# A change to a kernel

A Trainium2 kernel in Tile for eight cores. Each change is traced through the code before it is run; then its result is given, and at the end why.

## The inputs

From the reference program:

~~~python
D_MODEL = 2048
BATCH = 1
SEQ = 256
DEPTH = 2
N_MIXERS = 2
HEAD_DIM = 128
N_QK_HEADS = D_MODEL // HEAD_DIM
N_V_HEADS = 2 * N_QK_HEADS
QK_DIM = N_QK_HEADS * HEAD_DIM
V_DIM = N_V_HEADS * HEAD_DIM
GDN_CONV_DIM = 2 * QK_DIM + V_DIM
GDN_PROJ_DIM = GDN_CONV_DIM + V_DIM + 4 * N_V_HEADS
SHORT_CONV_WIDTH = 5
CHUNK = 64
CONF_WIDTH = 31
FFN_HIDDEN = (8 * D_MODEL + 3 * 256 - 1) // (3 * 256) * 256
N_GDN_LAYERS = (DEPTH + 1) // 2
N_CONF_LAYERS = DEPTH // 2
RMS_EPS = 1e-6
LN_EPS = 1e-5
L2_EPS = 1e-6
kernel_name = "hybrid_gdn_conformer_encoder"
_drawn_inputs = setup_float32
def setup_float32(seed: int = 0) -> dict:
    key = jax.random.key(0)
    ks = iter(jax.random.split(key, 32))
    f32 = jnp.float32
    nrm = lambda shape, s: jax.random.normal(next(ks), shape, f32) * s
    D = D_MODEL
    dt = jnp.exp(jax.random.uniform(next(ks), (N_GDN_LAYERS, 2, N_V_HEADS), f32,
                                    float(np.log(1e-3)), float(np.log(1e-1))))
    return {
        "x": nrm((BATCH, SEQ, D), 1.0),
        "c": nrm((BATCH, D), 1.0),
        "ada_w": nrm((DEPTH, D, 6 * D), 0.5 * D ** -0.5),
        "ada_b": nrm((DEPTH, 6 * D), 0.02),
        "norm_w": 1.0 + nrm((DEPTH, 4, D), 0.1),
        "gdn_in_w": nrm((N_GDN_LAYERS, D, GDN_PROJ_DIM), D ** -0.5),
        "gdn_conv_w": nrm((N_GDN_LAYERS, SHORT_CONV_WIDTH, GDN_CONV_DIM), SHORT_CONV_WIDTH ** -0.5),
        "gdn_A_log": jnp.log(jax.random.uniform(next(ks), (N_GDN_LAYERS, 2, N_V_HEADS), f32, 1.0, 16.0)),
        "gdn_dt_bias": dt + jnp.log(-jnp.expm1(-dt)),
        "gdn_norm_w": 1.0 + nrm((N_GDN_LAYERS, HEAD_DIM), 0.1),
        "gdn_out_w": nrm((N_GDN_LAYERS, V_DIM, D), V_DIM ** -0.5),
        "cf_pw1_w": nrm((N_CONF_LAYERS, D, 2 * D), D ** -0.5),
        "cf_pw1_b": nrm((N_CONF_LAYERS, 2 * D), 0.02),
        "cf_dw_w": nrm((N_CONF_LAYERS, CONF_WIDTH, D), CONF_WIDTH ** -0.5),
        "cf_dw_b": nrm((N_CONF_LAYERS, D), 0.02),
        "cf_ln_w": 1.0 + nrm((N_CONF_LAYERS, D), 0.1),
        "cf_ln_b": nrm((N_CONF_LAYERS, D), 0.02),
        "cf_pw2_w": nrm((N_CONF_LAYERS, D, D), D ** -0.5),
        "cf_pw2_b": nrm((N_CONF_LAYERS, D), 0.02),
        "ffn_in_w": nrm((DEPTH, D, 2 * FFN_HIDDEN), D ** -0.5),
        "ffn_out_w": nrm((DEPTH, FFN_HIDDEN, D), FFN_HIDDEN ** -0.5),
    }
def setup_float32(seed=0):
    import zlib
    import numpy as np
    out = dict(_drawn_inputs(seed))
    spreads = {}
    factors = {'cf_pw1_b': 5.313, 'cf_dw_b': 3.037, 'cf_ln_b': 5.366, 'cf_pw2_b': 3.136}
    for name, (base, spread) in spreads.items():
        noise = np.random.default_rng([zlib.crc32(name.encode()), seed]).standard_normal(out[name].shape)
        drawn = base * np.exp(spread * noise) if base else spread * noise
        out[name] = __import__('jax').numpy.asarray(drawn.astype(out[name].dtype))
    for name, factor in factors.items():
        out[name] = (out[name] * factor).astype(out[name].dtype)
    return out
def setup_inputs():
    return {k: jnp.asarray(v).astype(jnp.bfloat16) for k, v in setup_float32(0).items()}
~~~

## The kernel

This version passes the check below. Parts that the changes do not touch are left out, as marked.

~~~python
import numpy as np
import ml_dtypes
import concourse.bass as bass
from concourse import mybir
BF = mybir.dt.bfloat16
F32 = mybir.dt.float32
ALU = mybir.AluOpType
# ... lines 8 to 13 stand in the diff
    p = np.arange(128)
    d, t = p // 64, p % 64
    c = {}
    same = d[:, None] == d[None, :]
    tj = np.arange(64)
    lv = []
    for s in (1, 2, 4, 8, 16, 32):
# ... lines 21 to 24 left out
        lv.append((f | b).astype(np.float32))
# ... lines 26 to 29 left out
    for h in range(2):
# ... lines 31 to 33 left out
        bfs.append(sel)
    bfs.append(np.ones((128, 128), np.float32))
# ... lines 36 to 53 left out
def kernel(tc, ins, outs):
    nc = tc.nc
    V, S, P, T = nc.vector, nc.scalar, nc.gpsimd, nc.tensor
    pid = nc.sync.partition_id()
    pidv = nc.vector.partition_id()
    pids = nc.scalar.partition_id()
    pidp = nc.gpsimd.partition_id()
    x, c = ins["x"], ins["c"]
    out = outs[0]
# ... lines 63 to 69 stand in the diff
            tc.psum_pool(name="psa", bufs=1) as psa:
        def nosync(later, earlier):
            tc.add_manual_dep(later.ins, earlier.ins.name,
                              mybir.DependencyInfo(mybir.DependencyClass.NoSync, mybir.DependencyReason.DATA), reason="order")
        def pf():
            return psf.tile([128, 512], F32, name="pf", tag="pf")
        def ps(dt=F32):
            return psp.tile([128, 512] if dt == F32 else [128, 1024], dt, name="ps", tag="ps")
# ... lines 78 to 89 stand in the diff
            v = t[:, 0:16 * n].rearrange("p (k c) -> p k c", k=16)
            src = w[:, bass.ds(off, n)].rearrange("(k p) c -> p k c", p=128)
            for hh in range(2):
                wload(v[:, hh * 8:hh * 8 + 8, :], src[:, hh * 8:hh * 8 + 8, :])
            return v
        def load_rows(w, row0, nk, last=128):
            t = wtile()
# ... lines 97 to 101 left out
        c16 = cp.tile([16, 128], BF, name="c16")
        S.dma_start(out=c16[:], in_=c[0].rearrange("(k p) -> k p", p=128))
        cbf = cp.tile([128, cst["bf"].shape[1]], BF, name="cbf")
        S.dma_start(out=cbf[:, 0:128], in_=cbf_d[:, 0:128])
        rows = cp.tile([128, 128], BF, name="rows")
        P.memset(rows[:], 0.0)
        gcw, dww = ins["gdn_conv_w"][0], ins["cf_dw_w"][0]
# ... lines 109 to 115 left out
        dtb = cp.tile([128, 4], BF, name="dtb")
        alg = cp.tile([128, 4], BF, name="alg")
        for d in range(2):
            for tl, nm in ((dtb, "gdn_dt_bias"), (alg, "gdn_A_log")):
                P.dma_start(out=tl[d * 64:d * 64 + 64, :], in_=ins[nm][0, d:d + 1, bass.ds(pidp * 4, 4)].partition_broadcast(64))
        ROW_DW = []
        late_small = []
        for m in range(2):
            late_small.append(P.dma_start(out=rows[r0:r0 + 31, :], in_=dww[:, bass.ds(pidp * 256 + m * 128, 128)]))
            ROW_DW.append(r0)
            r0 += 31
        ROWV = {}
        for nm, src, base in (("pa", ins["cf_pw1_b"], 0), ("pg", ins["cf_pw1_b"], 2048), ("db", ins["cf_dw_b"], 0),
                              ("lw", ins["cf_ln_w"], 0), ("lb", ins["cf_ln_b"], 0)):
            late_small.append(P.dma_start(out=rows[r0:r0 + 2, :], in_=src[0, bass.ds(pidp * 256 + base, 256)].rearrange("(m p) -> m p", m=2)))
            ROWV[nm] = r0
            r0 += 2
        late_small.append(P.dma_start(out=rows[r0:r0 + 1, :], in_=ins["gdn_norm_w"][0:1, :]))
        ROWV["gn"] = r0
# ... lines 135 to 142 stand in the diff
        def load_ada(i, v):
# ... lines 144 to 149 stand in the diff
        mh2 = cp.tile([128, 2], F32, name="mh2")
        P.memset(mh2[:], -0.5)
        r0_ = cp.tile([128, 2], F32, name="r0_")
        brow, nwrow = {}, {}
        def load_adarows(i):
            brow[i] = cp.tile([1, 6, 256], BF, name=f"brow{i}", tag="brow")
            nwrow[i] = cp.tile([1, 4, 256], BF, name=f"nwrow{i}", tag="nwrow")
# ... lines 157 to 159 left out
        ident = cbf[:, 0:128]
        sil0 = S.preload_act_table_set("silu_and_others")
        pst = ps(BF)
        T.transpose(pst[:, 0:16], c16[:], ident[0:16, 0:16])
        cond = cp.tile([128, 16], BF, name="cond")
        nosync(S.activation(cond[:], pst[:, 0:16], ACT.Silu), sil0)
        cond32 = cp.tile([128, 16, 32], BF, name="cond32")
        V.tensor_copy(out=cond32[:], in_=cond[:].unsqueeze(2).to_broadcast([128, 16, 32]))
        warm = cp.tile([128, 512], BF, name="warm")
# ... lines 169 to 172 left out
        for a in range(2):
            V.scalar_tensor_tensor(out=xr[:, a, 0:1024], in0=xin[:, a, 0:1024], scalar=1.0, in1=xin[:, a, 0:1024], op0=ALU.mult, op1=ALU.mult, accum_out=ss0[:, a:a + 1])
            last_sq = S.activation(xr[:, a, 1024:2048], xin[:, a, 1024:2048], ACT.Square, accum_out=ss0[:, 2 + a:3 + a])
# ... lines 176 to 180 left out
            V.tensor_scalar(out=xr[:, a, 0:1280], in0=xin[:, a, 0:1280], scalar1=r0_[:, a:a + 1], scalar2=None, op0=ALU.mult)
            last_x = S.activation(xr[:, a, 1280:2048], xin[:, a, 1280:2048], ACT.Copy, scale=r0_[:, a:a + 1])
        cf = cp.tile([128, cst["f32"].shape[1]], F32, name="cf")
# ... lines 184 to 187 left out
        ones_bf = cbf[:, 896:1024]
# ... lines 189 to 201 left out
        gw = ins["gdn_in_w"][0]
        gt = {}
        wba_t = wtile()
# ... lines 205 to 208 left out
        gt["k"] = load_cols(gw, 2048 + pid * 256)
        gt["v0"] = load_cols(gw, 4096 + pid * 512)
        gt["v1"] = load_cols(gw, 4096 + pid * 512 + 256)
        gt["q"] = load_cols(gw, pid * 256)
        gt["z0"] = load_cols(gw, 8192 + pid * 512)
# ... lines 214 to 219 stand in the diff
        nosync(S.dma_start(out=cf[:], in_=cf_d[:, :]), last_x)
        mods = {}
        KIND = {0: ("B", 1), 1: ("A", 1), 2: ("G", 1), 3: ("B", 2), 4: ("A", 2), 5: ("G", 2)}
        NW = {1: 0, 2: 1, 4: 2, 5: 3}
        def ada_rows(i, vs, tagn, tiled=True):
            row = cp.tile([1, len(vs), 256], BF, name=f"row{tagn}", tag="row")
            for n, v in enumerate(vs):
                w = ada_tiles[i, v]
                if tiled:
                    pa = psa.tile([128, 512], F32, name="pa", tag="pa")
                    for kk in range(4):
                        for q in range(4):
                            k = kk * 4 + q
                            T.matmul(pa[q * 32:q * 32 + 32, 0:256], lhsT=cond32[:, k, :], rhs=w[:, k, :],
                                     start=(kk == 0), stop=(kk == 3), tile_position=(0, q * 32))
                    av = s2.tile([128, 256], F32, name="av")
                    V.tensor_copy(out=av[:], in_=pa[:, 0:256])
                    pr = psa.tile([128, 512], F32, name="pr", tag="pa")
                    T.matmul(pr[0:1, 0:256], lhsT=s4, rhs=av[:], start=True, stop=True)
                else:
                    pr = ps()
                    for k in range(16):
                        T.matmul(pr[0:1, 0:256], lhsT=cond[:, k:k + 1], rhs=w[:, k, :], start=(k == 0), stop=(k == 15))
                if v in NW:
                    t1 = s2.tile([1, 256], F32, name="t1")
                    V.scalar_tensor_tensor(out=t1[:], in0=pr[0:1, 0:256], scalar=1.0, in1=brow[i][:, v, :], op0=ALU.add, op1=ALU.add)
                    V.tensor_tensor(out=row[:, n, :], in0=t1[:], in1=nwrow[i][:, NW[v], :], op=ALU.mult)
                else:
                    V.tensor_tensor(out=row[:, n, :], in0=pr[0:1, 0:256], in1=brow[i][:, v, :], op=ALU.add)
            vt = cp.tile([8, len(vs), 256], BF, name=f"vt{tagn}", tag="vt")
            with tc.collective(replica_groups=GROUPS, shared_outs=[vt[:]], sems=1) as cc:
                inc = cc.remote_dma_broadcast_einops(
                    vt[:].rearrange("r v c -> r (v c)"), row[:].rearrange("r v c -> r (v c)"),
                    remote_sem=cc.sems[0], repeat="R o f -> S (R o) f")
                cc.wait_inc(cc.sems[0], inc, acquire=[vt[:]])
            return vt
        def ada_bcast(i, vs, vt, after=None):
            for n, v in enumerate(vs):
                pb = psa.tile([128, 512], F32, name="pbm", tag="pa")
                for h in range(2):
                    T.matmul(pb[:, h * 256:h * 256 + 256], lhsT=sel[h], rhs=vt[:, n, :], start=True, stop=True)
                k, b = KIND[v]
                m = cp.tile([128, 512], BF, name=f"mod{k}{b}", tag=f"mod{k}{b}")
# ... lines 263 to 266 left out
        xres = cp.tile([128, 512], F32, name="xres")
        ssx = [cp.tile([128, 4], F32, name=f"ssx{h}") for h in range(2)]
# ... lines 269 to 273 left out
        def gather_h(mk, bias):
            hts, pts = [], []
            for hf in range(2):
                pt = ps()
                for jj in range(2):
                    sl = slice(hf * 256 + jj * 128, hf * 256 + jj * 128 + 128)
                    T.matmul(pt[:, jj * 128:jj * 128 + 128], lhsT=bias[:, sl], rhs=ident, start=(jj == 0), stop=False, skip_group_check=True)
                pts.append(pt)
            for hf in range(2):
                pt = pts[hf]
                hb = mk(hf)
                for jj in range(2):
                    T.matmul(pt[:, jj * 128:jj * 128 + 128], lhsT=hb[:, jj * 128:jj * 128 + 128], rhs=ident, start=False, stop=True, skip_group_check=True)
# ... lines 287 to 292 left out
                hts.append(ht[:].rearrange("c r (j a g p) -> c r j a g p", j=2, a=2, g=4))
            return hts
        def hmov(hts, k):
            hf, g, j = k // 8, (k % 8) // 2, k % 2
            return hts[hf][:, :, j, :, g, :].rearrange("c r a p -> c a r p")
        def boundary(ysend, i, b, nxt=None, extra=None):
            psum = [ps(), ps()]
            pg = ps()
# ... lines 301 to 303 left out
            for hf in range(2):
                yr = g4p.tile([128, 8, 256], BF, name=f"yr{hf}", tag="g4")
# ... lines 306 to 312 left out
                for rr in range(8):
                    T.matmul(o, lhsT=ident, rhs=yr[:, rr, :], start=(rr == 0), stop=(rr == 7 and extra is None))
# ... lines 315 to 324 left out
            mv = s2.tile([128, 4], F32, name="mv")
            V.tensor_copy(out=mv[:, 0:nst], in_=pg[:, 0:nst])
            r1 = s2.tile([128, 1], F32, name="r1")
            P.tensor_tensor(out=r1[:], in0=mv[:, 0:1], in1=mhalf, op=ALU.pow)
# ... lines 329 to 335 left out
            V.scalar_tensor_tensor(out=mw[:, 0:1], in0=mv[:, 2:3], scalar=r1[:], in1=mv[:, 1:2], op0=ALU.mult, op1=ALU.add)
            V.scalar_tensor_tensor(out=mw[:, 1:2], in0=mw[:, 0:1], scalar=r1[:], in1=mv[:, 3:4], op0=ALU.mult, op1=ALU.add)
# ... lines 338 to 345 left out
            hts = gather_h(mk, mods[nxt[0], "B", nxt[1]])
            x_sumsq()
            return hts
        def out_proj(lhsTs, wrow):
            ys = []
            nk = len(lhsTs)
            n = 0
            for hf in range(2):
                y = g4p.tile([128, 2, 4, 256], BF, name=f"ys{hf}", tag="g4")
                for a in range(2):
                    for cb in range(2):
                        p = ps()
                        for k in range(nk):
                            lt = lhsTs[k]
                            kr = lt.shape[0]
                            T.matmul(p[:], lhsT=lt[:, a * 128:a * 128 + 128],
                                     rhs=wrow(k)[0:kr, (hf * 2 + cb) * 512:(hf * 2 + cb) * 512 + 512],
# ... lines 363 to 369 left out
                ys.append(y)
            return ys
        vt0 = ada_rows(0, [1, 0], "0a", tiled=False)
        xT = [s2.tile([128, 8, 256], BF, name=f"hT{hf}") for hf in range(2)]
        for a in range(2):
            for kk in range(2):
                pt = ps(BF)
                for k in range(8):
                    T.transpose(pt[:, k * 128:k * 128 + 128], xr[:, a, (kk * 8 + k) * 128:(kk * 8 + k) * 128 + 128], ident)
# ... lines 379 to 385 left out
        for n in range(2):
            for hh in range(2):
                T.transpose(pab[:, (n * 2 + hh) * 8:(n * 2 + hh) * 8 + 8], vt0[:, n, hh * 128:hh * 128 + 128], ident[0:8, 0:8])
        ab0 = cp.tile([128, 2, 8, 2], F32, name="ab0")
        for n in range(2):
            V.tensor_copy(out=ab0[:, n].rearrange("p r h -> p h r"), in_=pab[:, n * 16:n * 16 + 16].rearrange("p (h r) -> p h r", h=2))
        for k in range(16):
# ... lines 393 to 397 left out
            else:
                S.activation(hx, hx, ACT.Identity, scale=sc, bias=bi)
        def hmov0(k):
            return xT[k // 8][:, k % 8, :]
        pv = ps(BF)
        T.transpose(pv[:, 0:128], rows[:], ident)
        chv = cp.tile([128, 128], F32, name="chv")
        V.tensor_copy(out=chv[:], in_=pv[:, 0:128])
        wba = cp.tile([128, 16, 4, 4], BF, name="wba")
        V.tensor_copy(out=wba[:], in_=wba_full.rearrange("p k (t h) -> p k t h", t=4)[:, :, :, bass.ds(pidv * 4, 4)])
        def build_diag(dst, col):
            n = dst.shape[1]
            for i0 in range(0, n, 4):
                m = min(4, n - i0)
                P.tensor_tensor(out=dst[:, i0:i0 + m], in0=ident.unsqueeze(1).to_broadcast([128, m, 128]),
                                in1=chv[:, col + i0:col + i0 + m].unsqueeze(2).to_broadcast([128, m, 128]), op=ALU.mult)
# ... lines 414 to 418 left out
            dv = g4p.tile([128, 2, 5, 128], BF, name=f"diagv{m2}", tag="g4")
# ... lines 420 to 424 left out
        halves = (slice(0, 8), slice(8, 16))
        dirs = (slice(0, 64), slice(64, 128))
        def flat(ap):
            return ap.rearrange("p u j -> p (u j)")
        pba = ps()
# ... lines 430 to 432 left out
        V.tensor_copy(out=bfm[:], in_=pba[0:16, 0:256])
        pba = ps()
# ... lines 435 to 443 left out
        beta = sp.tile([128, 16], F32, name="beta")
        beta_act = S.activation(beta[:], bav[:, 0].rearrange("p n h -> p (n h)"), ACT.Tanh, scale=0.5)
        V.tensor_scalar(out=beta[:], in0=beta[:], scalar1=0.5, scalar2=0.5, op0=ALU.mult, op1=ALU.add)
        raw = g4p.tile([128, 8, 260], BF, name="raw", tag="raw", bufs=1)
        V.memset(raw[:], 0.0)
        ksil = g2p.tile([128, 2, 256], BF, name="ksil", tag="g2")
        qsil = sp.tile([128, 2, 256], BF, name="qsil")
        vrep = sp.tile([128, 4, 4, 2, 64], BF, name="vrep")
        zs = sp.tile([128, 4, 256], BF, name="zs")
        def proj(wt, m):
            p = pf()
            for k in range(16):
                T.matmul(p[:, 0:256], lhsT=wt[:, k, m * 128:m * 128 + 128], rhs=hmov0(k), start=(k == 0), stop=(k == 15))
            return p
        def conv_one(n, key, wt, m):
            p = proj(wt, m)
            S.copy(out=raw[:, n, 2:258], in_=p[:, 0:256])
            if n < 2 or n >= 4:
                pc_ = ps() if n < 2 else psa.tile([128, 512], F32, name="pcv", tag="pa")
                dg = diag5[:, n] if n < 2 else diagv[n - 4]
                for tap in range(5):
                    T.matmul(pc_[:, 0:256], lhsT=dg[:, tap, :], rhs=raw[:, n, tap:tap + 256], start=(tap == 0), stop=(tap == 4))
                if n < 2:
                    return S.activation(ksil[:, m, :], pc_[:, 0:256], ACT.Silu)
                return S.activation(vrep[:, n - 4], pc_[:, 0:256].rearrange("p (n j) -> p n j", n=4).unsqueeze(2).to_broadcast([128, 4, 2, 64]), ACT.Silu)
            acc = s2.tile([128, 256], F32, name=f"cacc{n % 2}")
            w0 = ROW_CONV[key]
            V.tensor_scalar(out=acc[:], in0=raw[:, n, 0:256], scalar1=chv[:, w0:w0 + 1], scalar2=None, op0=ALU.mult)
            for tap in range(1, 5):
                V.scalar_tensor_tensor(out=acc[:], in0=raw[:, n, tap:tap + 256], scalar=chv[:, w0 + tap:w0 + tap + 1],
                                       in1=acc[:], op0=ALU.mult, op1=ALU.add)
            return S.activation(qsil[:, m, :], acc[:], ACT.Silu)
        for n in range(2):
            last_silu = conv_one(n, ("k", n), gt["k"], n)
# ... lines 478 to 481 left out
        def le(*a, **k):
            r = S.activation(*a, **k)
            nosync(r, tab1)
            le_ops.append(r)
# ... lines 486 to 489 left out
        V.tensor_tensor(out=sx[:], in0=bav[:, 1], in1=dtb[:].unsqueeze(1).to_broadcast([128, 4, 4]), op=ALU.add)
        sxa = sp.tile([128, 4, 4], F32, name="sxa")
        V.scalar_tensor_tensor(out=sxa[:], in0=sx[:], scalar=-1.0, in1=sx[:], op0=ALU.mult, op1=ALU.min)
        le(sxa[:], sxa[:], ACT.Exp)
        le(sxa[:], sxa[:], ACT.Ln, bias=one_c)
        V.scalar_tensor_tensor(out=sx[:], in0=sx[:], scalar=0.0, in1=sxa[:], op0=ALU.max, op1=ALU.add)
        gg = sp.tile([128, 16], F32, name="gg")
        V.scalar_tensor_tensor(out=gg[:].rearrange("p (n h) -> p n h", n=4), in0=sx[:], scalar=-1.0,
                               in1=nA[:].unsqueeze(1).to_broadcast([128, 4, 4]), op0=ALU.mult, op1=ALU.mult)
        gb8 = [vec_b(gg[:, h], 8) for h in halves]
        rs_ = [g2p.tile([128, 8, 64], F32, name=f"rs{h}", tag="g2") for h in range(2)]
        dec = g2p.tile([128, 16, 64], BF, name="dec", tag="g2")
        def decay(dst, tri, rh, h):
            p = ps()
            for d in range(2):
                T.matmul(p[dirs[d], :], lhsT=tri[dirs[d], dirs[d]], rhs=flat(rh[dirs[d]]), start=True, stop=True)
            le(flat(dst[:, halves[h]]), p[:], ACT.Exp)
        for h in range(2):
            V.tensor_tensor(out=rs_[h][:], in0=gb8[h], in1=ms.unsqueeze(1).to_broadcast([128, 8, 64]), op=ALU.mult)
        for h in range(2):
            decay(dec, tri_incl, rs_[h], h)
        sq = g2p.tile([128, 2, 256], BF, name="sq", tag="g2")
        V.tensor_tensor(out=sq[:], in0=ksil[:], in1=ksil[:], op=ALU.mult)
        kr = g2p.tile([128, 2, 4, 2, 64], BF, name="kr", tag="g2")
        rn = g2p.tile([128, 2, 256], BF, name="rn", tag="g2")
        lnt = g2p.tile([128, 512], F32, name="lnt", tag="g2")
        p = ps()
        T.matmul(p[:], lhsT=ones_bf, rhs=sq[:].rearrange("p m t -> p (m t)"), start=True, stop=True)
        rnf = rn[:].rearrange("p m t -> p (m t)")
        le(lnt[:], p[:], ACT.Ln, bias=eps6)
        le(rnf, lnt[:], ACT.Exp, scale=-0.5)
        for rp in range(2):
            V.tensor_tensor(out=kr[:, :, :, rp, :].rearrange("p m n j -> p (m n) j"),
                            in0=rnf.rearrange("p (m j) -> p m j", j=64),
                            in1=ksil[:].rearrange("p m (n j) -> p (m n) j", j=64), op=ALU.mult)
        pc = ps()
# ... lines 526 to 534 left out
        V.tensor_tensor(out=beg[:], in0=beta[:], in1=eg, op=ALU.mult)
        Lc = g2p.tile([128, 16, 64], BF, name="Lc", tag="g2")
        V.tensor_tensor(out=dec[:], in0=dec[:], in1=vec_b(beta[:], 16), op=ALU.mult)
        p = ps()
        for n in range(4):
            for m in range(2):
                T.matmul(p[:, (n * 2 + m) * 64:(n * 2 + m) * 64 + 64], lhsT=kr[:, m, n].rearrange("p r j -> p (r j)"),
                         rhs=kr[:, m, n, 0, :], start=True, stop=True)
        for h in range(2):
            V.tensor_tensor(out=Lc[:, halves[h]].rearrange("p (n b) j -> p n b j", b=2),
                            in0=p[:, h * 256:h * 256 + 256].rearrange("p (n j) -> p n j", n=4).unsqueeze(2).to_broadcast([128, 4, 2, 64]),
                            in1=dec[:, halves[h]].rearrange("p (n b) j -> p n b j", b=2), op=ALU.mult)
        def mlevel(i, eng):
            M = g2p.tile([128, 16, 64], BF, name="Mlev", tag="mlev", bufs=6)
            for h in halves:
                eng.tensor_tensor(out=M[:, h], in0=Lc[:, h], in1=mlev[i].unsqueeze(1).to_broadcast([128, 8, 64]), op=ALU.mult)
            return M
        identb = eyec.unsqueeze(1).to_broadcast([128, 8, 64])
        Ms = [mlevel(0, V), mlevel(1, V)]
        X = g2p.tile([128, 16, 64], BF, name="Xt", tag="g2")
        Y = g2p.tile([128, 16, 64], BF, name="Yt", tag="g2")
        P1 = g2p.tile([128, 16, 64], BF, name="P1t", tag="g2")
        def bmm(p, A, B, h, acc=False):
            for u in range(8):
                for d in range(2):
                    pr = dirs[d]
                    T.matmul(p[pr, u * 64:u * 64 + 64], lhsT=A[pr, h * 8 + u, :], rhs=B[pr, h * 8 + u, :],
                             start=not acc, stop=True, skip_group_check=acc)
        for h in range(2):
            p = ps()
            for u in range(8):
                for d in range(2):
                    T.matmul(p[dirs[d], u * 64:u * 64 + 64], lhsT=Ms[0][dirs[d], h * 8 + u, :], rhs=ident[dirs[d], dirs[d]], start=True, stop=True)
            V.tensor_tensor(out=Y[:, halves[h]], in0=identb, in1=p[:].rearrange("p (u j) -> p u j", u=8), op=ALU.subtract)
            V.tensor_tensor(out=X[:, halves[h]], in0=identb, in1=Ms[0][:, halves[h]], op=ALU.subtract)
        ri_ = [g2p.tile([128, 8, 64], F32, name=f"ri{h}", tag="g2") for h in range(2)]
        decT = g2p.tile([128, 16, 64], BF, name="decT", tag="g2")
        for h in range(2):
            V.tensor_tensor(out=ri_[h][:], in0=gb8[h], in1=mi.unsqueeze(1).to_broadcast([128, 8, 64]), op=ALU.mult)
            decay(decT, tri_strict, ri_[h], h)
        V.tensor_tensor(out=decT[:], in0=decT[:], in1=m_inclT.unsqueeze(1).to_broadcast([128, 16, 64]), op=ALU.mult)
        egd = g2p.tile([128, 16, 64], BF, name="egd", tag="g2")
        V.tensor_tensor(out=egd[:], in0=vec_b(eg, 16), in1=eyec.unsqueeze(1).to_broadcast([128, 16, 64]), op=ALU.mult)
        ktok = g2p.tile([128, 8, 128], BF, name="ktok", tag="g2")
        for hh in range(2):
            p = ps()
            for q in range(4):
                n, m = hh * 2 + q // 2, q % 2
                T.matmul(p[:, q * 128:q * 128 + 128], lhsT=kr[:, m, n].rearrange("p r j -> p (r j)"), rhs=ident, start=True, stop=True)
            S.copy(out=ktok[:, hh * 4:hh * 4 + 4].rearrange("p u d -> p (u d)"), in_=p[:])
        def silu_late(op):
            for l in le_ops:
                nosync(op, l)
            return op
        Ms += [mlevel(i, P) for i in range(2, 6)]
        kbg = g4p.tile([128, 16, 128], BF, name="kbg", tag="g4")
        ktl = g4p.tile([128, 16, 128], BF, name="ktl", tag="g4")
        for dst, sc in ((kbg, beg[:]), (ktl, et)):
            for bb in range(2):
                P.tensor_tensor(out=dst[:].rearrange("p (n b) d -> p n b d", b=2)[:, :, bb], in0=ktok[:],
                                in1=sc.rearrange("p (n b) -> p n b", b=2)[:, :, bb].unsqueeze(2).to_broadcast([128, 8, 128]), op=ALU.mult)
        cdI = [g2p.tile([128, 8, 128], BF, name=f"cdI{d}", tag="mlev", bufs=6) for d in range(2)]
        for d in range(2):
            for j, n in enumerate(((1, 2), (2, 1))[d]):
                last_pool = P.tensor_tensor(out=cdI[d][:, j * 4:j * 4 + 4], in0=ident.unsqueeze(1).to_broadcast([128, 4, 128]),
                                in1=cd[d][:, n * 4:n * 4 + 4].unsqueeze(2).to_broadcast([128, 4, 128]), op=ALU.mult)
        for lev in range(1, 6):
            M = Ms[lev]
            if lev > 1:
                silu_late(conv_one(lev + 2, ("v", lev - 2), gt["v0"] if lev < 4 else gt["v1"], lev % 2))
            for h in range(2):
                p = ps()
                bmm(p, M, Y, h)
                S.activation(flat(P1[:, halves[h]]), p[:], ACT.Copy, scale=-1.0)
            for h in range(2):
                p = ps()
                bmm(p, X, P1, h)
                V.tensor_tensor(out=flat(Y[:, halves[h]]), in0=flat(Y[:, halves[h]]), in1=p[:], op=ALU.add)
                if lev < 5:
                    p2 = ps()
                    if h == 0:
                        T.matmul(p2[:], lhsT=ident, rhs=flat(X[:, halves[h]]), start=True, stop=False, skip_group_check=True)
                    bmm(p2, P1, X, h, acc=(h == 0))
                    if h == 0:
# ... lines 619 to 669 stand in the diff
            def u_mm(s):
                vps[s] = ps()
                for h in range(4):
                    for d in range(2):
                        ch = (s, 3 - s)[d]
                        T.matmul(vps[s][dirs[d], h * 128:h * 128 + 128], lhsT=Y[dirs[d], ch * 4 + h, :],
                                 rhs=vtok[dirs[d], ch * 4 + h], start=(h == 0), stop=(s == 0), skip_group_check=True)
            u_mm(0)
            u_mm(1)
            for s in range(4):
                ch = (s, 3 - s)
                vp = vps[s]
                for hp in range(2):
                    if s > 0:
                        for h in (hp * 2, hp * 2 + 1):
                            for d in range(2):
                                T.matmul(vp[dirs[d], h * 128:h * 128 + 128], lhsT=wT[:, ch[d] * 4 + h, d * 64:d * 64 + 64],
                                         rhs=Sst[d][:, ch[d], h], start=False, stop=True, skip_group_check=True)
                    for d in range(2):
                        pr = dirs[d]
                        dst = vnew[pr, ch[d], hp * 2:hp * 2 + 2].rearrange("p h e -> p (h e)")
                        src_ = vp[pr, hp * 256:hp * 256 + 256]
                        if d == 0:
                            last_vnew = V.tensor_copy(out=dst, in_=src_)
# ... lines 694 to 700 stand in the diff
                                for h in (hp * 2, hp * 2 + 1):
                                    T.matmul(sps[d][:, h * 128:h * 128 + 128], lhsT=cdI[d][:, (s - 1) * 4 + h], rhs=Sst[d][:, ch[d], h],
                                             start=(h == 0), stop=False, skip_group_check=True)
                    for hp in range(2):
                        for h in (hp * 2, hp * 2 + 1):
                            for d in range(2):
                                T.matmul(sps[d][:, h * 128:h * 128 + 128], lhsT=ktl[dirs[d], ch[d] * 4 + h], rhs=vnew[dirs[d], ch[d], h],
                                         start=(h == 0 and s == 0), stop=True, skip_group_check=True)
                        for d in range(2):
                            nx = ch[d] + (1 if d == 0 else -1)
                            dst = Sst[d][:, nx, hp * 2:hp * 2 + 2].rearrange("p h e -> p (h e)")
                            src_ = sps[d][:, hp * 256:hp * 256 + 256]
                            if d == 1:
                                S.copy(out=dst, in_=src_)
                            else:
# ... lines 716 to 721 stand in the diff
        V.tensor_scalar(out=zg[:], in0=zs[:], scalar1=chv[:, ROWV["gn"]:ROWV["gn"] + 1], scalar2=None, op0=ALU.mult)
        og = g2p.tile([128, 4, 256], BF, name="og", tag="g2")
        for hp in range(2):
            p2 = ps()
            for hh in range(2):
                T.matmul(p2[:, hh * 256:hh * 256 + 256], lhsT=ones_bf, rhs=sqq[:, hp, :], start=(hh == 0), stop=False, skip_group_check=True)
            p = ps()
            for hh in range(2):
                h = hp * 2 + hh
                for n in range(4):
                    u = n * 4 + h
                    o = p[:, hh * 256 + n * 64:hh * 256 + n * 64 + 64]
                    T.matmul(o, lhsT=vnew[:, n, h], rhs=AT[:, u], start=True, stop=False)
                    if n > 0:
                        T.matmul(o, lhsT=Sst[0][:, n, h], rhs=qg[0][:, u], start=False, stop=(n == 3))
                    if n < 3:
                        T.matmul(o, lhsT=Sst[1][:, n, h], rhs=qg[1][:, u], start=False, stop=True)
            o2 = g2p.tile([128, 512], BF, name=f"o2{hp}", tag="g2")
            S.activation(o2[:], p[:], ACT.Square)
            T.matmul(p2[:], lhsT=ones_bf, rhs=o2[:], start=False, stop=True, skip_group_check=True)
            ro = g2p.tile([128, 512], F32, name=f"ro{hp}", tag="g2")
            nosync(S.activation(ro[:], p2[:], ACT.Ln, bias=eps_q, scale=1.0 / 128), tab2)
            last_exp = S.activation(ro[:], ro[:], ACT.Exp, scale=-0.5)
            nosync(last_exp, tab2)
            pz = g2p.tile([128, 512], F32, name=f"pz{hp}", tag="g2")
            V.tensor_tensor(out=pz[:], in0=zg[:, hp * 2:hp * 2 + 2].rearrange("p h t -> p (h t)"), in1=p[:], op=ALU.mult)
            V.tensor_tensor(out=og[:, hp * 2:hp * 2 + 2].rearrange("p h t -> p (h t)"), in0=ro[:], in1=pz[:], op=ALU.mult)
        xq = cp.tile([128, 512], BF, name="xq")
# ... lines 750 to 754 left out
        nosync(V.tensor_copy(out=xres[:], in_=xq[:]), last_vnew)
        x_sumsq()
        ys = out_proj([og[:, h, :] for h in range(4)], lambda k: go[k // 2][:, k % 2, :])
        nosync(S.preload_act_table_set("silu_and_others"), last_exp)
        ada_bcast(0, [2, 4, 3, 5], vt, last_exp)
        load_adarows(1)
        def load_ffn(i):
            w = ins["ffn_in_w"][i]
            wr = w.rearrange("(k p) (t c) -> p k t c", p=128, t=2)
            tiles = []
            for k0 in range(0, 16, 3):
                nk = min(3, 16 - k0)
                t = wtile()
                v = t[:, 0:nk * 1408].rearrange("p (k t c) -> p k t c", k=nk, t=2)
                for kk in range(nk):
                    wload(v[:, kk], wr[:, k0 + kk, :, bass.ds(pid * 704, 704)])
                    tiles.append(v[:, kk])
            return tiles
        def load_ffn_out(i):
# ... lines 774 to 788 stand in the diff
                w = 128 if b < 5 else 64
                sg = s2.tile([128, 256], F32, name="sg")
                S.activation(sg[0:w, :], accs[b][0:w, 0:256], ACT.Silu)
                V.tensor_tensor(out=hid[0:w, b, :], in0=sg[0:w, :], in1=accs[b][0:w, 256:512], op=ALU.mult)
# ... lines 793 to 801 stand in the diff
        ada_bcast(1, [1, 0, 2, 4, 3, 5], vt)
        pw = ins["cf_pw1_w"][0]
        wa = load_cols(pw, pid * 256)
        wg = load_cols(pw, 2048 + pid * 256)
        pb2 = cp.tile([8, 256], BF, name="pb2")
        S.dma_start(out=pb2[:], in_=ins["cf_pw2_b"][0].rearrange("(r c) -> r c", r=8))
# ... lines 808 to 815 stand in the diff
        V.tensor_scalar(out=hb_g[:], in0=chv[:, ROWV["pg"]:ROWV["pg"] + 2], scalar1=0.5, scalar2=None, op0=ALU.mult)
        up = sp.tile([128, 2, 286], BF, name="up")
        P.memset(up[:], 0.0)
        for m in range(2):
            pA = ps()
            for t, w in ((0, wa), (1, wg)):
                for k in range(16):
                    T.matmul(pA[:, t * 256:t * 256 + 256], lhsT=w[:, k, m * 128:m * 128 + 128], rhs=hmov(hts, k),
                             start=(k == 0), stop=(k == 15))
            th = s2.tile([128, 256], F32, name="th")
            last_th = S.activation(th[:], pA[:, 256:512], ACT.Tanh, scale=0.5, bias=hb_g[:, m:m + 1])
            V.tensor_scalar(out=th[:], in0=th[:], scalar1=0.5, scalar2=0.5, op0=ALU.mult, op1=ALU.add)
            V.scalar_tensor_tensor(out=up[:, m, 15:271], in0=pA[:, 0:256], scalar=chv[:, ROWV["pa"] + m:ROWV["pa"] + m + 1],
                                   in1=th[:], op0=ALU.add, op1=ALU.mult)
        u1 = g2p.tile([128, 2, 2, 256], BF, name="u1", tag="g2")
        for m in range(2):
            p = ps()
# ... lines 833 to 836 left out
        pst_ = ps()
        for w in range(2):
            for m in range(2):
                T.matmul(pst_[0:1, w * 256:w * 256 + 256], lhsT=ones_bf[:, 0:1], rhs=u1[:, w, m, :], start=(m == 0), stop=(m == 1))
        strow = g2p.tile([1, 512], F32, name="strow", tag="g2")
        V.tensor_copy(out=strow[:], in_=pst_[0:1, :])
        stall = g2p.tile([8, 512], F32, name="stall", tag="g2")
# ... lines 844 to 846 left out
        pb = ps()
        T.matmul(pb[:], lhsT=ones_f[0:8, :], rhs=stall[:], start=True, stop=True)
        mu = g2p.tile([128, 256], F32, name="mu", tag="g2")
        V.tensor_scalar(out=mu[:], in0=pb[:, 0:256], scalar1=1.0 / 2048, scalar2=None, op0=ALU.mult)
        m2 = g2p.tile([128, 256], F32, name="m2", tag="g2")
        V.tensor_tensor(out=m2[:], in0=mu[:], in1=mu[:], op=ALU.mult)
        V.scalar_tensor_tensor(out=m2[:], in0=pb[:, 256:512], scalar=1.0 / 2048, in1=m2[:], op0=ALU.mult, op1=ALU.subtract)
        V.tensor_scalar(out=m2[:], in0=m2[:], scalar1=0.0, scalar2=1e-5, op0=ALU.max, op1=ALU.add)
# ... lines 855 to 857 left out
        nosync(S.activation(m2[:], m2[:], ACT.Exp, scale=-0.5), tab3)
        un = g2p.tile([128, 2, 256], BF, name="un", tag="g2")
        for m in range(2):
            tt = s2.tile([128, 256], F32, name="tt")
            V.tensor_tensor(out=tt[:], in0=u1[:, 0, m, :], in1=mu[:], op=ALU.subtract)
            V.tensor_tensor(out=tt[:], in0=tt[:], in1=m2[:], op=ALU.mult)
            S.activation(un[:, m, :], tt[:], ACT.Silu, scale=chv[:, ROWV["lw"] + m:ROWV["lw"] + m + 1],
# ... lines 865 to 871 stand in the diff
            fin = s2.tile([128, 8, 256], BF, name=f"hT{hf}")
            with tc.collective(replica_groups=GROUPS, shared_outs=[fin[:]], sems=1) as cc:
                inc = cc.remote_dma_broadcast_einops(fin[:], xo[:, hf * 256:hf * 256 + 256], remote_sem=cc.sems[0], repeat="R p f -> S p R f")
                cc.wait_inc(cc.sems[0], inc, acquire=[fin[:]])
# ... lines 876 to 879 left out
~~~

## The check

Each version is built for the chip and then run in the instruction-level simulator with its race detector on. The run must end, and the outputs must be finite and agree with the reference within bounds. A version can fail by a data race, a semaphore race, a deadlock, NaN or inf, wrong values, a read of memory that it has not written, or a refusal by the build. The simulator fills memory that was never written with NaN and refuses most reads of bytes that still belong to an earlier tile. Tile gives a tile its slot at its first write; tiles of one tag take their slots in the order in which the code first writes them, while other ready work may be reordered; a deadlock over slots is found when the kernel is built.

## Change 1, to the kernel above

~~~diff
--- before.py
+++ after.py
@@ -8,6 +8,7 @@
 ACT = mybir.ActivationFunctionType
 AX = mybir.AxisListType
 GROUPS = [list(range(8))]
+RING = 8
 def input_shard_spec():
     return {}
 def _consts():
@@ -63,7 +64,7 @@
     cst = _consts()
     cbf_d = nc.inline_tensor(cst["bf"], name="cbf_const")
     cf_d = nc.inline_tensor(cst["f32"], name="cf_const")
-    with tc.sbuf_pool(name="cp", bufs=1) as cp, tc.sbuf_pool(name="wp", bufs=8) as wp, \
+    with tc.sbuf_pool(name="cp", bufs=1) as cp, tc.sbuf_pool(name="wp", bufs=RING) as wp, \
             tc.sbuf_pool(name="sp", bufs=1) as sp, tc.sbuf_pool(name="g4p", bufs=8) as g4p, \
             tc.sbuf_pool(name="g2p", bufs=11) as g2p, tc.sbuf_pool(name="s2", bufs=1) as s2, \
             tc.psum_pool(name="psp", bufs=5) as psp, tc.psum_pool(name="psf", bufs=2) as psf, \
@@ -78,12 +79,22 @@
         wdmas = []
         def wload(dst, src):
             i = nc.sync.dma_start(out=dst, in_=src)
+            tile_dmas[-1].append(i)
             if len(wdmas) >= 8:
                 tc.add_manual_dep(i.ins, wdmas[-3].ins.name,
                                   mybir.DependencyInfo(mybir.DependencyClass.Sync, mybir.DependencyReason.DATA),
                                   reason="throttle")
             wdmas.append(i)
+        tile_dmas = []
+        def gate(first, n, instr):
+            for t in range(first + RING, first + RING + n):
+                if t < len(tile_dmas):
+                    for i in tile_dmas[t]:
+                        tc.add_manual_dep(i.ins, instr.ins.name,
+                                          mybir.DependencyInfo(mybir.DependencyClass.Sync, mybir.DependencyReason.DATA),
+                                          reason="gate")
         def wtile():
+            tile_dmas.append([])
             return wp.tile([128, 4224], BF, name="wt", tag="wt")
         def load_cols(w, off, n=256):
             t = wtile()
@@ -135,8 +146,6 @@
         r0 += 1
         xin_t = wtile()
         xin = xin_t[:, 0:4096].rearrange("p (a d) -> p a d", a=2)
-        xr_t = wtile()
-        xr = xr_t[:, 0:4096].rearrange("p (a d) -> p a d", a=2)
         ada_b, norm_w = ins["ada_b"], ins["norm_w"]
         ada_w = ins["ada_w"]
         ada_tiles = {}
@@ -144,6 +153,8 @@
             ada_tiles[i, v] = load_cols(ada_w[i], v * 2048 + pid * 256)
         for a in range(2):
             wload(xin[:, a, :], x[0, a * 128:a * 128 + 128, :])
+        xr_t = wtile()
+        xr = xr_t[:, 0:4096].rearrange("p (a d) -> p a d", a=2)
         load_ada(0, 1)
         load_ada(0, 0)
         ss0 = cp.tile([128, 4], F32, name="ss0")
@@ -214,6 +225,7 @@
         gt["z1"] = load_cols(gw, 8192 + pid * 512 + 256)
         for v in (2, 4, 3):
             load_ada(0, v)
+        go_at = len(tile_dmas)
         go = [load_rows(ins["gdn_out_w"][0], pid * 512 + kk * 256, 2) for kk in range(2)]
         load_ada(0, 5)
         nosync(S.dma_start(out=cbf[:, 128:], in_=cbf_d[:, 128:]), last_x)
@@ -619,51 +631,22 @@
                         S.copy(out=flat(X[:, halves[h]]), in_=p2[:])
                     else:
                         V.tensor_tensor(out=flat(X[:, halves[h]]), in0=flat(X[:, halves[h]]), in1=p2[:], op=ALU.add)
-        vt = ada_rows(0, [2, 4, 3, 5], "0b")
-        for n in range(2, 4):
-            sl_ = silu_late(conv_one(n, ("q", n - 2), gt["q"], n % 2))
-        AT = g2p.tile([128, 16, 64], BF, name="AT", tag="g2")
-        p = pf()
-        for n in range(4):
-            for m in range(2):
-                T.matmul(p[:, (n * 2 + m) * 64:(n * 2 + m) * 64 + 64], lhsT=kr[:, m, n].rearrange("p r j -> p (r j)"),
-                         rhs=qsil[:, m, n * 64:n * 64 + 64], start=True, stop=True)
-        for h in range(2):
-            V.tensor_tensor(out=AT[:, halves[h]].rearrange("p (n b) j -> p n b j", b=2),
-                            in0=p[:, h * 256:h * 256 + 256].rearrange("p (n j) -> p n j", n=4).unsqueeze(2).to_broadcast([128, 4, 2, 64]),
-                            in1=decT[:, halves[h]].rearrange("p (n b) j -> p n b j", b=2), op=ALU.mult)
-        qg = [g2p.tile([128, 16, 64], BF, name=f"qg{d}", tag="g2") for d in range(2)]
-        qv = qsil[:].rearrange("p m (n j) -> p n m j", j=64)
-        for d in range(2):
+        with tc.high_priority():
+            vtok = g4p.tile([128, 16, 128], BF, name="vtok", tag="g4")
+            for n in (0, 3, 1, 2):
+                p = ps()
+                for h in range(4):
+                    T.matmul(p[:, h * 128:h * 128 + 128], lhsT=vrep[:, h, n].rearrange("p r j -> p (r j)"), rhs=ident, start=True, stop=True)
+                V.tensor_tensor(out=vtok[:, n * 4:n * 4 + 4], in0=p[:].rearrange("p (u d) -> p u d", u=4),
+                                in1=beta[:, n * 4:n * 4 + 4].unsqueeze(2).to_broadcast([128, 4, 128]), op=ALU.mult)
+            wT = g4p.tile([128, 16, 128], BF, name="wT", tag="g4")
             for h in range(2):
-                p = pf()
-                T.matmul(p[:], lhsT=ones_bf[dirs[d], :], rhs=flat(egd[dirs[d], halves[h]]), start=True, stop=True)
-                for m in range(2):
-                    V.tensor_tensor(
-                        out=qg[d][:, halves[h]].rearrange("p (n m b) j -> p n m b j", n=2, m=2)[:, :, m],
-                        in0=qv[:, h * 2:h * 2 + 2, m].unsqueeze(2).to_broadcast([128, 2, 2, 64]),
-                        in1=p[:].rearrange("p (n m b j) -> p n m b j", n=2, m=2, b=2)[:, :, m], op=ALU.mult)
-        sqq = g2p.tile([128, 2, 256], BF, name="sqq", tag="g2")
-        V.scalar_tensor_tensor(out=sqq[:], in0=qsil[:], scalar=128 * 128 * 1e-6, in1=qsil[:], op0=ALU.mult, op1=ALU.mult)
-        vtok = g4p.tile([128, 16, 128], BF, name="vtok", tag="g4")
-        for n in (0, 3, 1, 2):
-            p = ps()
-            for h in range(4):
-                T.matmul(p[:, h * 128:h * 128 + 128], lhsT=vrep[:, h, n].rearrange("p r j -> p (r j)"), rhs=ident, start=True, stop=True)
-            V.tensor_tensor(out=vtok[:, n * 4:n * 4 + 4], in0=p[:].rearrange("p (u d) -> p u d", u=4),
-                            in1=beta[:, n * 4:n * 4 + 4].unsqueeze(2).to_broadcast([128, 4, 128]), op=ALU.mult)
-        wT = g4p.tile([128, 16, 128], BF, name="wT", tag="g4")
-        for h in range(2):
-            pw_ = [ps(), ps()]
-            for u in range(8):
+                pw_ = [ps(), ps()]
+                for u in range(8):
+                    for d in range(2):
+                        T.matmul(pw_[d][:, u * 64:u * 64 + 64], lhsT=kbg[dirs[d], h * 8 + u], rhs=Y[dirs[d], h * 8 + u], start=True, stop=True)
                 for d in range(2):
-                    T.matmul(pw_[d][:, u * 64:u * 64 + 64], lhsT=kbg[dirs[d], h * 8 + u], rhs=Y[dirs[d], h * 8 + u], start=True, stop=True)
-            for d in range(2):
-                S.activation(wT[:, halves[h], dirs[d]], pw_[d][:].rearrange("p (u j) -> p u j", u=8), ACT.Copy, scale=-1.0)
-        for m in range(4):
-            p = proj(gt["z0"] if m < 2 else gt["z1"], m % 2)
-            sl_ = silu_late(S.activation(zs[:, m, :], p[:, 0:256], ACT.Silu))
-        with tc.high_priority():
+                    S.activation(wT[:, halves[h], dirs[d]], pw_[d][:].rearrange("p (u j) -> p u j", u=8), ACT.Copy, scale=-1.0)
             vnew = g4p.tile([128, 4, 4, 128], BF, name="vnew", tag="g4")
             Sst = [g4p.tile([128, 4, 4, 128], BF, name=f"Sst{d}", tag="g4") for d in range(2)]
             vps = {}
@@ -694,7 +677,7 @@
                         else:
                             S.copy(out=dst, in_=src_)
                 if s < 3:
-                    sps = [pf(), pf()]
+                    sps = [ps(), ps()]
                     if s > 0:
                         for hp in range(2):
                             for d in range(2):
@@ -716,6 +699,35 @@
                                 V.tensor_copy(out=dst, in_=src_)
                     if s < 2:
                         u_mm(s + 2)
+        vt = ada_rows(0, [2, 4, 3, 5], "0b")
+        for n in range(2, 4):
+            sl_ = silu_late(conv_one(n, ("q", n - 2), gt["q"], n % 2))
+        AT = g2p.tile([128, 16, 64], BF, name="AT", tag="g2")
+        p = pf()
+        for n in range(4):
+            for m in range(2):
+                T.matmul(p[:, (n * 2 + m) * 64:(n * 2 + m) * 64 + 64], lhsT=kr[:, m, n].rearrange("p r j -> p (r j)"),
+                         rhs=qsil[:, m, n * 64:n * 64 + 64], start=True, stop=True)
+        for h in range(2):
+            V.tensor_tensor(out=AT[:, halves[h]].rearrange("p (n b) j -> p n b j", b=2),
+                            in0=p[:, h * 256:h * 256 + 256].rearrange("p (n j) -> p n j", n=4).unsqueeze(2).to_broadcast([128, 4, 2, 64]),
+                            in1=decT[:, halves[h]].rearrange("p (n b) j -> p n b j", b=2), op=ALU.mult)
+        qg = [g2p.tile([128, 16, 64], BF, name=f"qg{d}", tag="g2") for d in range(2)]
+        qv = qsil[:].rearrange("p m (n j) -> p n m j", j=64)
+        for d in range(2):
+            for h in range(2):
+                p = pf()
+                T.matmul(p[:], lhsT=ones_bf[dirs[d], :], rhs=flat(egd[dirs[d], halves[h]]), start=True, stop=True)
+                for m in range(2):
+                    V.tensor_tensor(
+                        out=qg[d][:, halves[h]].rearrange("p (n m b) j -> p n m b j", n=2, m=2)[:, :, m],
+                        in0=qv[:, h * 2:h * 2 + 2, m].unsqueeze(2).to_broadcast([128, 2, 2, 64]),
+                        in1=p[:].rearrange("p (n m b j) -> p n m b j", n=2, m=2, b=2)[:, :, m], op=ALU.mult)
+        sqq = g2p.tile([128, 2, 256], BF, name="sqq", tag="g2")
+        V.scalar_tensor_tensor(out=sqq[:], in0=qsil[:], scalar=128 * 128 * 1e-6, in1=qsil[:], op0=ALU.mult, op1=ALU.mult)
+        for m in range(4):
+            p = proj(gt["z0"] if m < 2 else gt["z1"], m % 2)
+            sl_ = silu_late(S.activation(zs[:, m, :], p[:, 0:256], ACT.Silu))
         tab2 = S.preload_act_table_set("natural_log_exp_and_others")
         nosync(tab2, sl_)
         zg = g4p.tile([128, 4, 256], F32, name="zg", tag="g4")
@@ -774,15 +786,17 @@
             w = ins["ffn_out_w"][i]
             tl = [load_rows(w, pid * 704, 2), load_rows(w, pid * 704 + 256, 2), load_rows(w, pid * 704 + 512, 2, last=64)]
             return lambda k: tl[k // 2][:, k % 2, :]
-        def ffn(i, wi, wo, hts):
+        def ffn(i, wi, wo, hts, g=None):
             accs = [ps() for _ in range(4)] + [pf() for _ in range(2)]
             for k in range(16):
                 mv = hmov(hts, k)
                 for b in range(6):
                     w = 128 if b < 5 else 64
                     for t in range(2):
-                        T.matmul(accs[b][0:w, t * 256:t * 256 + 256], lhsT=wi[k][:, t, b * 128:b * 128 + w], rhs=mv,
+                        mm = T.matmul(accs[b][0:w, t * 256:t * 256 + 256], lhsT=wi[k][:, t, b * 128:b * 128 + w], rhs=mv,
                                  start=(k == 0 and t == 0), stop=(k == 15), skip_group_check=True)
+                        if k == 0 and b == 0 and t == 0 and g:
+                            gate(*g, mm)
             hid = g4p.tile([128, 6, 256], BF, name="hid", tag="g4")
             lt = []
             for b in range(6):
@@ -793,9 +807,10 @@
                 lt.append(hid[0:w, b, :])
             return out_proj(lt, wo)
         wi0 = load_ffn(0)
+        wo0_at = len(tile_dmas)
         wo0 = load_ffn_out(0)
         hts = boundary(ys, 0, 1, (0, 2))
-        ys = ffn(0, wi0, wo0, hts)
+        ys = ffn(0, wi0, wo0, hts, (go_at, 2))
         for v in (1, 0, 2, 4, 3, 5):
             load_ada(1, v)
         vt = ada_rows(1, [1, 0, 2, 4, 3, 5], "1")
@@ -808,8 +823,10 @@
         ddw = [wtile()[:, 0:3968].rearrange("p (t c) -> p t c", t=31) for _ in range(2)]
         for m in range(2):
             build_diag(ddw[m], ROW_DW[m])
+        w2_at = len(tile_dmas)
         w2 = load_rows(ins["cf_pw2_w"][0], pid * 256, 2)
         wi1 = load_ffn(1)
+        wo1_at = len(tile_dmas)
         wo1 = load_ffn_out(1)
         hts = boundary(ys, 0, 2, (1, 1))
         hb_g = sp.tile([128, 2], F32, name="hb_g")
@@ -865,7 +882,7 @@
                          bias=chv[:, ROWV["lb"] + m:ROWV["lb"] + m + 1])
         ys = out_proj([un[:, m, :] for m in range(2)], lambda k: w2[:, k, :])
         hts = boundary(ys, 1, 1, (1, 2), extra=pb2)
-        ys = ffn(1, wi1, wo1, hts)
+        ys = ffn(1, wi1, wo1, hts, (w2_at, 1))
         xo = boundary(ys, 1, 2)
         orr = out[0].rearrange("(a r p) (h g c) -> a g h p r c", a=2, r=8, h=2, g=4)
         for hf in range(2):
~~~

### Trace

1. The hunks, in order.
 - `RING = 8` is added; `wp` takes `bufs=RING`, still 8.
 - `wload` also does `tile_dmas[-1].append(i)`. `gate` adds Sync edges from DMAs of later weight tiles to a given instruction. `wtile` appends an empty list.
 - `xr_t = wtile()` moves below the two `wload(xin...)` lines.
 - `go_at`, `wo0_at`, `w2_at` and `wo1_at` record tile indices.
 - `vtok` and `wT` join the scan under `tc.high_priority()`. The scan's `sps` changes from tag `pf` (2 banks) to tag `ps` (5 banks). `ada_rows 0b`, the q convolution, `AT`, `qg`, `sqq` and `zs` move below the scan.
 - `ffn` gets `g`, keeps `mm`, and calls `gate` at the first matmul. The two calls pass `(go_at, 2)` and `(w2_at, 1)`.

2. Does each DMA land in the right list? `tile_dmas` is assigned before any `wtile` call runs. `xin_t = wtile()` gives entry 0, and `wload(xin...)` appends to entry 0 because `xr_t` now comes afterwards as entry 1. `load_cols` takes its tile and then loads, so `[-1]` is its own tile. The ddw tiles (filled by `build_diag` on Pool) have empty lists. The bookkeeping holds.

3. Is `xr` defined before use? `V.scalar_tensor_tensor(out=xr[:, a, 0:1024] ...)` stands well below the moved line, and `load_ada` does not name it. The slot is taken at the first write, not at the call. The move is harmless.

4. Tile numbers: xin 0, xr 1, ada 1 and 0 are 2 and 3, wba 4, k 5, v0 6, v1 7, q 8, z0 9, z1 10, ada 2, 4, 3 are 11 to 13, go 14 and 15, ada 5 is 16. `load_ffn(0)` steps k0 = 0, 3, ..., 15: six tiles, 17 to 22, the last with nk = 1. wo0 is 23 to 25. Layer 1 ada is 26 to 31, wa 32, wg 33, ddw 34 and 35, w2 36, wi1 37 to 42, wo1 43 to 45.

5. First gate: `range(14 + 8, 14 + 8 + 2)` is 22 and 23. Tile 22 holds only row block k = 15 of wi0; tile 23 is the first of wo0. Their DMAs wait for the matmul with k = 0, b = 0, t = 0. Does that matmul need tile 22 or a later one? It reads `wi[0]`, which is tile 17, and `hts` from the boundary. The boundary rests on `ys` (tiles 14, 15) and `mods` (tiles 11, 12, 13, 16). The k = 15 matmuls read tile 22, but they come later in PE order. No cycle.

6. The throttle makes each DMA depend on the third before it, so tiles 24 onwards queue behind the gated ones. Tiles 17 to 21 do not. Their slots: tiles 0 to 13 and 16 are released by work that precedes the FFN, and 14 and 15 by the `out_proj` before the boundary. With 17 to 21 held, three slots remain for 22, 23 and 24. Tile 25 needs a wi0 release, which the FFN provides. Nothing ahead of the first matmul asks for tile 22.

7. Second gate: `range(44, 45)` is tile 44, the second wo1 tile. The gating matmul reads tile 37 and `hts`. The boundary before it uses `w2` (36) through `out_proj`. Tile 44 is read only by the FFN's own `out_proj`. Again no cycle.

8. The gate's edges run from an instruction written earlier to one written later, where every printed `nosync` points backwards. Would the SP queue block? The graph is acyclic by steps 5 to 7, and edges are recorded for the pass pipeline, so the DMA is ordered after the matmul. Left-out collective lines could put work on the same queue, but the printed lines give no instruction that the first matmul needs behind a gated DMA. How the builder treats a forward edge is the remaining uncertainty.

9. Scan in PSUM, tag `ps`, 5 slots. First writes in order: vps0, vps1, sps0a, sps0b (s = 0), vps2, sps1a, sps1b (s = 1), vps3, sps2a, sps2b (s = 2).
 - The first five fit outright.
 - sps1a is sixth and needs one release: vps0 is finished by the s = 0 `vnew` copies.
 - sps1b is seventh. The sps0 pair is done once `Sst` is copied, which the s = 1 `vp` matmuls need anyway, and vps1 is done after its `vnew` copies, written before the s = 1 `sps` matmuls.
 - vps3 is eighth and needs three: vps0, sps0a, sps0b.
 - sps2a and sps2b need five in all; vps1 and then vps2 or sps1 supply the rest.
 No slot waits on a successor. The transient `p` of `vtok` and the two `pw_` pairs precede these and are evacuated by V and S.

10. Accumulation bits with the new tag. The Trainium skill's PSUM page says a matmul with the first flag clears the bits of the whole bank on its quadrants, and later unflagged ones overwrite where clear. `start=(h == 0 and s == 0)` for s = 0 and `start=(h == 0)` in the cdI loop for s > 0 flag h = 0 first for each d, with 128 output partitions, so stale bits from an earlier `ps` user are cleared. Shape and dtype equal those of `pf`.

11. Does the early scan read something now written later? It reads `vrep` (convolutions inside the level loop), `beta`, `kbg`, `Y`, `ktl`, `cdI` and `ident`: all written above. `qsil`, `AT`, `qg`, `sqq` and `zs` are not named in it; `qsil` is read only within the moved lines, and the other four are read from `zg` and the `p2` loop onwards, below their new place.

12. Pools. Order in tag `g4` stays vtok, wT, vnew, Sst0, Sst1, zg. The scan takes no `g2` slot, and AT, qg, sqq keep their relative order there. `pf` now serves only q, AT, qg and z, each evacuated at once.

13. ada_rows with tile 16: eight tiles (0 to 7) free slots for 8 to 15; the ninth release is ada 2 (tile 11), first in `[2, 4, 3, 5]`. Tile 16 therefore does not wait for the q convolution that follows. `ada_rows` uses `psa`, free after the `pcv` tiles.

14. Activation tables: the scan's S work is `copy` and `ACT.Copy`, and the ScalarE page says copy is in every set. `nosync(tab2, sl_)` still follows the last z Silu. `last_vnew` is assigned before its use.

15. The riskiest new access is the gated DMA of tile 22 under a forward edge. It closes on `lhsT=wi[k][...]` at k = 0, which reads tile 17. The second risk is `sps` in five banks, closed by the release order in step 9. The forecast is a pass, with a build-time slot deadlock as the main alternative.

Verdict before the run: it passes the check (chance of passing: 82 in 100).

### Result

The version passed the check.

## Why change 1 passed

A near version deadlocked:

~~~text
concourse.bass_interp.DeadlockException: Deadlock detected!
Core 0, ins I-2279, InstDMACopy from kernel.py::81 deadlocked waiting for instruction I-2608, InstMatmult from kernel.py::840 to complete in instruction I-2279
Core 0, ins I-2280, InstDMACopy from kernel.py::81 deadlocked waiting for instruction I-2608, InstMatmult from kernel.py::840 to complete in instruction I-2280
Core 0, ins I-2280, InstDMACopy from kernel.py::81 deadlocked waiting for instruction I-2279, InstDMACopy from kernel.py::81 to start in instruction I-2280
Core 0, ins I-2399, InstMatmult from kernel.py::245 deadlocked waiting for instruction I-2279, InstDMACopy from kernel.py::81 to complete in instruction I-2399
[cut]
~~~

From that version to this one:

~~~diff
--- before.py
+++ after.py
@@ -838,8 +838,6 @@
             for t, w in ((0, wa), (1, wg)):
                 for k in range(16):
-                    mm = T.matmul(pA[:, t * 256:t * 256 + 256], lhsT=w[:, k, m * 128:m * 128 + 128], rhs=hmov(hts, k),
-                                  start=(k == 0), stop=(k == 15))
-                    if m == 0 and t == 0 and k == 0:
-                        gate(wo0_at, 3, mm)
+                    T.matmul(pA[:, t * 256:t * 256 + 256], lhsT=w[:, k, m * 128:m * 128 + 128], rhs=hmov(hts, k),
+                             start=(k == 0), stop=(k == 15))
             th = s2.tile([128, 256], F32, name="th")
             last_th = S.activation(th[:], pA[:, 256:512], ACT.Tanh, scale=0.5, bias=hb_g[:, m:m + 1])
~~~

The easiest break is a gate that holds a load the gating matmul itself needs. `gate(first, n, instr)` makes the loads of the `n` tiles from `first + RING` on wait for `instr`.

By the printed `wtile` calls, `go_at` is 14, so `(go_at, 2)` gates tiles 22 and 23. The gating matmul reads `wi[0]`, in tile 17. Its `hts` depends on tiles 14 and 15 and on the modulation tiles 11, 12, 13 and 16. `(w2_at, 1)` gates tile 44, while that matmul reads tile 37. The condition `k == 0 and b == 0 and t == 0 and g` keeps the first gate acyclic, since the matmuls with `k == 15` read tile 22; no matmul of that loop reads tile 44.

The near version also called `gate(wo0_at, 3, mm)` at the first conformer matmul. With `wo0_at` 23, it gated tiles 31, 32 and 33: layer 1's last `ada_w` tile, `wa` and `wg`. That matmul reads `wa`, and its `hts` depends on tile 31, because `ada_rows` sends the rows of all six `ada_w` tiles in one broadcast.

In the message, I-2279 waits for matmul I-2608, and matmul I-2399 waits for I-2279. By the line numbers, I-2608 (840, in the hunk that starts at 838) is `mm`, and I-2399 (245) is the tiled matmul of `ada_rows`. The only gated tile that `ada_rows` reads is 31, so I-2279 and I-2280 are that tile's two halves; the cut part is not seen. The deciding rule, from the code and the message: an awaited instruction must not depend on the load that waits for it.

On a chip. No chip run of this version is shown, and a pass in the simulator leaves that open.

The trace in hindsight. The forecast was right. Steps 4, 5 and 7 decided it; their tile numbers recount correctly.

Step 6, "each DMA depend on the third before it", is false: `len(wdmas) >= 8` exempts the first eight. Step 12, "`pf` now serves only q, AT, qg and z", is false: `proj` uses `pf()` for the k and v convolutions too, and `ffn` takes two in `accs`. Neither changes the verdict.

Step 8 left the builder's treatment of a forward edge open. The pass settles that these edges build and run in the simulator; the near run shows that such an edge becomes a real wait. Step 8 also touched left-out collective lines, and step 13 assumed that any freed slot may be taken.

To carry over. When a change makes prefetch loads wait for a later compute instruction, number the tiles and follow that instruction's whole input chain, collectives and modulation included; no gated load may feed it.
